# A change to a kernel

A Trainium2 kernel in raw Bass for eight cores. Each change is traced through the code before it is run; then its result is given, and at the end why.

## The inputs

From the reference program:

~~~python
D_MODEL = 1024
BATCH = 1
SEQ = 1024
DEPTH = 1
CHUNK = 64
HEAD_DIM = 64
D_MIX = D_MODEL
ROPE_THETA = 10000.0
NORM_EPS = 1e-6
SUBLN_EPS = 1e-5
NEG_INF = -1e30
SWA_WIDTH = D_MIX // 2
SWA_HEADS = SWA_WIDTH // HEAD_DIM
SWA_KV_HEADS = 2
SWA_GROUP = SWA_HEADS // SWA_KV_HEADS
SWA_WINDOW = 128
SWA_WINDOW_CHUNKS = SWA_WINDOW // CHUNK
DIFF_WIDTH = D_MIX - SWA_WIDTH
DIFF_HEADS = DIFF_WIDTH // (2 * HEAD_DIM)
Q_BLOCK = 128
Q_A = SWA_HEADS * HEAD_DIM
K_A = SWA_KV_HEADS * HEAD_DIM
V_A = SWA_KV_HEADS * HEAD_DIM
G_A = SWA_WIDTH
Q_B = DIFF_HEADS * 2 * HEAD_DIM
K_B = DIFF_HEADS * 2 * HEAD_DIM
V_B = DIFF_HEADS * 2 * HEAD_DIM
G_B = DIFF_WIDTH
IN_COLS = [Q_A, K_A, V_A, G_A, Q_B, K_B, V_B, G_B]
SPLITS = [int(v) for v in np.cumsum(IN_COLS)[:-1]]
D_IN = int(sum(IN_COLS))
kernel_name = "hymba_swa_sink_diffattn_gated_trunk"
_drawn_inputs = setup_inputs
def setup_inputs(seed: int = 0) -> dict:
    key = jax.random.key(seed)
    ks = jax.random.split(key, 12)
    f32 = jnp.float32
    x = jax.random.normal(ks[0], (BATCH, SEQ, D_MODEL), f32)
    norm_w = 1.0 + 0.02 * jax.random.normal(ks[1], (DEPTH, D_MODEL), f32)
    w_in = jax.random.normal(ks[2], (DEPTH, D_MODEL, D_IN), f32) * D_MODEL ** -0.5
    sinks = 0.5 * jax.random.normal(ks[3], (DEPTH, SWA_HEADS), f32)
    lambda_q1 = 0.1 * jax.random.normal(ks[4], (DEPTH, HEAD_DIM), f32)
    lambda_k1 = 0.1 * jax.random.normal(ks[5], (DEPTH, HEAD_DIM), f32)
    lambda_q2 = 0.1 * jax.random.normal(ks[6], (DEPTH, HEAD_DIM), f32)
    lambda_k2 = 0.1 * jax.random.normal(ks[7], (DEPTH, HEAD_DIM), f32)
    subln_w = 1.0 + 0.02 * jax.random.normal(ks[8], (DEPTH, 2 * HEAD_DIM), f32)
    w_o = jax.random.normal(ks[9], (DEPTH, D_MIX, D_MODEL), f32) * D_MIX ** -0.5
    final_norm_w = 1.0 + 0.02 * jax.random.normal(ks[10], (D_MODEL,), f32)
    return {"x": x, "norm_w": norm_w, "w_in": w_in, "sinks": sinks,
            "lambda_q1": lambda_q1, "lambda_k1": lambda_k1,
            "lambda_q2": lambda_q2, "lambda_k2": lambda_k2,
            "subln_w": subln_w, "w_o": w_o, "final_norm_w": final_norm_w}
def setup_inputs(seed=0):
    import zlib
    import numpy as np
    out = dict(_drawn_inputs(seed))
    spreads = {}
    factors = {'norm_w': 3.843,
     'sinks': 64.0,
     'lambda_k1': 5.688,
     'lambda_q2': 6.038,
     'subln_w': 25.096,
     'final_norm_w': 8.493}
    for name, (base, spread) in spreads.items():
        noise = np.random.default_rng([zlib.crc32(name.encode()), seed]).standard_normal(out[name].shape)
        drawn = base * np.exp(spread * noise) if base else spread * noise
        out[name] = __import__('jax').numpy.asarray(drawn.astype(out[name].dtype))
    for name, factor in factors.items():
        out[name] = (out[name] * factor).astype(out[name].dtype)
    return out
~~~

## The kernel

This version passes the check below. Parts that the changes do not touch are left out, as marked.

~~~python
from contextlib import ExitStack
import numpy as np
from concourse import mybir
F32 = mybir.dt.float32
F32R = mybir.dt.float32r
ALU = mybir.AluOpType
ACT = mybir.ActivationFunctionType
AX_X = mybir.AxisListType.X
NCORES = 8
P = 128
S = 1024
D = 1024
HD = 64
CHUNK = 64
KD = D // P
NS = S // P
HALF = 512
NB = 4
NG = 4
NKV = 2
NCHUNK = S // CHUNK
SCALE = HD ** -0.5
LAMBDA_INIT = 0.8 - 0.6
NORM_EPS = 1e-6
SUBLN_EPS = 1e-5
NEG = -1e30
FAR = 1e30
FREQS = HD // 2
QA, KA, VA, GA, QB, KB, VB, GB = 0, 512, 640, 768, 1280, 1792, 2304, 2816
A, B = 0, 1
OWN = NS
N_ROWS = NS + 1
NEAR = (3, 7)
PASS = KD // 2
ROPES = [("kb", t) for t in range(6)] + [("qb", 0), ("kb", 6), ("qa", 0), ("kb", 7), ("ka", 0), ("ka", 1)]
ROPE_NO = {r: n for n, r in enumerate(ROPES)}
WHOLE = ("gb",)
def make_plan():
    plan = []
    def splits(*kinds):
        plan.extend(("fetch" if piece[0] in WHOLE else "split", piece) for piece in kinds)
    plan += [("warm",)]
    splits(("kb", 0), ("x", 0), ("kb", 1), ("x", 1), ("kb", 2), ("x", 2), ("kb", 3), ("x", 3))
    plan += [("first", p) for p in range(KD // 2)]
    splits(("x", 4), ("x", 5), ("x", 6), ("x", 7))
    plan += [("square", 0), ("square", 1), ("square", 2), ("rope", ("kb", 0)), ("sum", ("kb", 0))]
    splits(("qb", 0))
    plan += [("rope", ("kb", 1)), ("sum", ("kb", 1))]
    splits(("qb", 1))
    plan += [("keys", 4, 0, KD), ("turn", ("kb", 0)), ("turned", ("kb", 0)), ("rope", ("kb", 2)), ("sum", ("kb", 2)),
             ("keys", 5, 0, KD // 2), ("turn", ("kb", 1)), ("keys", 5, KD // 2, KD)]
    splits(("qb", 2))
    plan += [("square", 3), ("turned", ("kb", 1))]
    splits(("qb", 3))
    plan += [("turn", ("kb", 2)), ("turned", ("kb", 2)), ("rope", ("kb", 3)), ("sum", ("kb", 3)), ("own", "qb", 0, 4)]
    splits(("qa", 0))
    plan += [("square", 4), ("rope", ("kb", 4)), ("sum", ("kb", 4)), ("turn", ("kb", 3)), ("turned", ("kb", 3))]
    splits(("qa", 1))
    plan += [("square", 5), ("keys", 6, 0, KD // 2), ("turn", ("kb", 4)), ("rope", ("kb", 5)), ("turned", ("kb", 4)), ("sum", ("kb", 5))]
    splits(("qa", 2))
    plan += [("square", 7), ("half",)]
    splits(("qa", 3))
    plan += [("keys", 6, KD // 2, KD), ("turn", ("kb", 5)), ("rope", ("qb", 0)), ("turned", ("kb", 5)), ("sum", ("qb", 0)), ("whole",)]
    splits(("ga", 0))
    plan += [("square", 6), ("rope", ("kb", 6)), ("sum", ("kb", 6))]
    splits(("ga", 1))
    plan += [("own", "qa", 0, 3), ("turn", ("qb", 0)), ("own", "qa", 3, 4), ("turned", ("qb", 0)), ("rope", ("qa", 0)),
             ("sum", ("qa", 0)), ("keys", 7, 0, KD // 2), ("turn", ("kb", 6)), ("turned", ("kb", 6)), ("wzero",)]
    splits(("ga", 2))
    plan += [("keys", 7, KD // 2, KD), ("turn", ("qa", 0)), ("rope", ("kb", 7)), ("sum", ("kb", 7))]
    splits(("ga", 3))
    plan += [("own", "ga", 0, 2), ("turn", ("kb", 7)), ("turned", ("qa", 0)), ("turned", ("kb", 7)), ("own", "ga", 2, 3)]
    splits(("kva", 0))
    plan += [("own", "ga", 3, 4)]
    splits(("kva", 1), ("gb", 0), ("gb", 1), ("gb", 2))
    plan += [("lamdot",), ("lamexp",), ("scores", 0), ("max", 0), ("gate", "ga"), ("exp", 0), ("lambda",), ("window", 0), ("norm", 0),
             ("scores", 1), ("weights", 0), ("max", 1), ("parted", 0), ("exp", 1), ("own", "gb", 0, 1), ("norm", 1)]
    splits(("h", 0), ("gb", 3))
    plan += [("scores", 2), ("weights", 1), ("window", 1), ("max", 2), ("parted", 1), ("exp", 2), ("norm", 2), ("rope", ("ka", 0)),
             ("rope", ("ka", 1)), ("scores", 3), ("weights", 2), ("own", "gb", 1, 2), ("max", 3), ("parted", 2), ("exp", 3),
             ("sum", ("ka", 0)), ("sum", ("ka", 1)), ("norm", 3), ("own", "gb", 2, 3), ("turn", ("ka", 0)), ("turn", ("ka", 1)),
             ("turned", ("ka", 0)), ("turned", ("ka", 1)), ("own", "gb", 3, 4), ("weights", 3), ("parted", 3)]
    plan += [("gate", "gb")]
    splits(("h", 1))
    plan += [("wscores", 0)]
    coming = {0: [("h", 2), ("h", 3)], 1: [("h", 4)], 2: [("vb", 0), ("h", 5)], 3: [("vb", 1), ("h", 6)], 4: [("h", 7)],
              5: [("wo", 6), ("vb", 2)], 6: [("wo", 7), ("vb", 3), ("wo", 0), ("wo", 1)], 7: [("wo", k) for k in (2, 3, 4, 5)]}
    windows = {0: [("wscores", 1), ("wsoftmax",), ("wexp", 0), ("wexp", 1)], 1: [("wnorm",), ("wparts",)], 2: [("wturn",)],
               3: [("wvalues",), ("gateturn",), ("wmix",)]}
    for g in range(2 * PASS):
        c, r = divmod(g, PASS)
        plan += [("gather", c, r)]
        if c == 1:
            plan += [("values", r)]
        if r == PASS - 1:
            plan += [("gathered", dt) for dt in range(c * PASS, (c + 1) * PASS)]
        plan += windows.get(g, [])
        splits(*coming[g])
    plan += [("values", dt) for dt in range(PASS, KD - 1)]
    plan += [("values", KD - 1), ("out", 0, 0, 3), ("headsum", 0), ("headsum", 1), ("gated",), ("subnorm", 0), ("subnorm", 1),
             ("out", 1, 0, 3), ("out", 2, 0, 3), ("mixturn", 0), ("out", 3, 0, 3), ("mixturn", 1)]
    plan += [("out", k, c, c + 1) for c in range(3) for k in range(NG, KD)] + [("result",)]
    return plan
PLAN = make_plan()
PIECES = [("rows", st[1]) if st[0] == "square" else st[1] for st in PLAN if st[0] in ("split", "fetch", "square")]
NP_ = len(PIECES)
NUMBER = {piece: n for n, piece in enumerate(PIECES)}
CONSTS_AT = NUMBER["kva", 0]
RAW_SLOTS = 5
EARLY_SLOTS = 8
IN_ROPE = [("x", 5), ("x", 6), ("x", 7)]
EARLY_PIECES = PIECES[:4]
EARLY = [(("kb", 0), 0, HALF), (("x", 0), 0, HALF // 2), (("x", 0), HALF // 2, HALF), (("kb", 0), HALF, D), (("x", 0), HALF, D)]
EARLY += [(piece, half * HALF, (half + 1) * HALF) for half in range(2) for piece in EARLY_PIECES[2:]]
TABLES_AT = len(EARLY_PIECES) + EARLY_SLOTS + len(IN_ROPE) - 1
WHOLE_SLOTS = 3
BEHIND = TABLES_AT + 1 + WHOLE_SLOTS
IN_WHOLE = PIECES[BEHIND - WHOLE_SLOTS:BEHIND]
NO_WAIT = [piece for piece in PIECES[len(EARLY_PIECES):BEHIND] if piece not in IN_ROPE and piece not in IN_WHOLE]
WHOLES = [piece for piece in PIECES if piece[0] in WHOLE]
WHOLE_NO = {piece: n for n, piece in enumerate(WHOLES)}
LATER = [n for n in range(BEHIND, NP_) if PIECES[n] not in WHOLES]
def raw_slot(n):
    return (LATER.index(n) - 1) % RAW_SLOTS
def raw_before(n):
    earlier = [m for m in (*range(len(EARLY_PIECES)), *LATER) if m < n and (m if m < BEHIND else raw_slot(m)) == raw_slot(n)]
    return PIECES[earlier[-1]] if earlier else None
def early_count(piece, column):
    return next(n for n, (p, first, last) in enumerate(EARLY) if p == piece and first <= column < last) + 1
WARM = 9
PARTED_BY_DVE = (0, 1, 2, 3)
OUT_SHARES = ((0, HALF, 4), (HALF, 3 * HALF // 2, 5), (3 * HALF // 2, D, 2))
STORES = ((0, 5 * D // 8), (5 * D // 8, D))
RINGED = ("qb", "qa", "ga", "kva", "h", "vb", "wo")
SCALED = ("x", "vb", "h")
IN_NEAR = [("wo", KD - 2), ("wo", KD - 1)]
RING = [piece for piece in PIECES if piece[0] in RINGED and piece not in IN_NEAR]
RING_NO = {piece: n for n, piece in enumerate(RING)}
FIRST_SLOTS, ALL_SLOTS = 5, 7
POOL_LO = []
KT_SLOTS = 2
def ring_slot(n):
    before = FIRST_SLOTS + KT_SLOTS
    if n < 2 * before:
        return n % before if n % before < FIRST_SLOTS else ALL_SLOTS + n % before - FIRST_SLOTS
    return (n - 2 * before + FIRST_SLOTS) % ALL_SLOTS
def ring_before(n):
    earlier = [m for m in range(n) if ring_slot(m) == ring_slot(n)]
    return earlier[-1] if earlier else None
def build(nc, pieces, norm_w, cos_t, sin_t, mask_t, wmask_t, sinks, lam_t, subln_w, final_w, x_own, out):
    with ExitStack() as ctx:
        def keep(name, shape, dt=F32, stack=ctx):
            return stack.enter_context(nc.sbuf_tensor(name, shape, dt))
# ... lines 154 to 230 left out
        ps = ctx.enter_context(nc.psum_tensor("ps", [P, 8, HALF], F32))
        def sem(name):
            return ctx.enter_context(nc.semaphore(name))
# ... lines 234 to 252 left out
        ring_used = sem("ring_used")
        evac_ok = sem("evac_ok")
        rope_cos_ok = sem("rope_cos_ok")
        rope_sin_ok = sem("rope_sin_ok")
        rope_ok = sem("rope_ok")
        turn_ok = sem("turn_ok")
        turn_hi = sem("turn_hi")
# ... lines 260 to 264 left out
        tanh_ok = sem("tanh_ok")
        silu_ok = sem("silu_ok")
        gate_ok = sem("gate_ok")
        scores_ok = sem("scores_ok")
# ... lines 269 to 318 left out
        SPLIT = [p for p in PIECES if p[0] != "rows" and p not in WHOLES]
# ... lines 320 to 324 left out
        assert sorted(plan_squares) == list(range(NS))
        turns = [st[1] for st in PLAN if st[0] == "turn"]
        turned_lo = [which for which in turns if which[0] in ("qa", "ka")]
        ropes = [st[1] for st in PLAN if st[0] == "rope"]
        assert ropes == ROPES
        def hi_count(piece):
            return plan_splits.index(piece) + 1
        def wait_split(eng, piece):
            if piece in EARLY_PIECES:
                eng.wait_ge(early_lo, early_count(piece, D - 1))
            elif piece in POOL_LO:
                eng.wait_ge(lo_pool, pool_pieces.index(piece) + 1)
            else:
                eng.wait_ge(lo_dve, dve_pieces.index(piece) + 1)
        def rows_count(t):
            return plan_squares.index(t) + 1
        part_used = []
        for st in PLAN:
            if st[0] == "own":
                part_used += [(st[1], p) for p in range(st[2], min(st[3], 3))]
            if st == ("window", 1):
                part_used.append(("kva", 0))
            if st[0] == "out" and st[1] < NG and st[3] == len(OUT_SHARES):
                part_used.append(("wo", st[1]))
        def released(piece):
            kind, p = piece
            if piece in part_used:
                return ring_used, part_used.index(piece) + 1
            if kind == "h":
                c, r = divmod(p, PASS)
                return (ahsum_ok, (c + 1) * PASS) if r == PASS - 1 else (gather_ok, c * (PASS - 1) + r + 1)
            if kind == "vb":
                return values_ok, 2 * p + 2
            return proj_ok, proj_count(("ka", 1) if kind == "kva" else (kind, 0))
        def ring_of(piece):
            slot = ring_slot(RING_NO[piece])
            if slot >= ALL_SLOTS:
                return ring_c[:, slot - ALL_SLOTS]
            return ring_a[:, slot] if slot < FIRST_SLOTS else ring_b[:, slot - FIRST_SLOTS]
        def parts_of(piece):
            kind, p = piece
            if kind == "kb":
                return [wkb[:, part, 2 * p:2 * p + 2, :].rearrange("p k c -> p (k c)") for part in range(2)]
            if kind == "x":
                side, first = slice(p // 4 * P, (p // 4 + 1) * P), 2 * (p % 4)
                return [x_pairs[:, :, part, first:first + 2, side].rearrange("p t k c -> p k t c") for part in range(2)]
            if piece in IN_NEAR:
                first = 4 * IN_NEAR.index(piece)
                return [x_pairs[:, NS // 2 - 1, part, first:first + 4, :].rearrange("p k c -> p (k c)") for part in range(2)]
            return [ring_of(piece)[:, part, :] for part in range(2)]
        def raw_of(piece):
            n = NUMBER[piece]
            if piece in IN_ROPE:
                return (rope_raw, rope_cos, rope_sin)[IN_ROPE.index(piece)][:].rearrange("p r c -> p (r c)")
            if piece in IN_WHOLE:
                return raw_whole[:, IN_WHOLE.index(piece), :]
            return raw_early[:, NO_WAIT.index(piece), :] if n < BEHIND else raw[:, raw_slot(n), :]
        def columns(piece, source, first, last):
            hi, lo = parts_of(piece)
            if piece[0] != "x":
                return source[:, first:last], hi[:, first:last], lo[:, first:last]
            block, tiles = first // HALF, slice(first % HALF // P, (last - 1) % HALF // P + 1)
            return (source[:, first:last].rearrange("p (t c) -> p t c", c=P), hi[:, block, tiles], lo[:, block, tiles])
        def scaled_runs(piece):
            runs = []
            for b in range(2):
                if piece[0] == "h":
                    tile = piece[1] % PASS + b * PASS
                    scale = rstd[:, tile:tile + 1]
                else:
                    k = 2 * (piece[1] % 4) + b
                    scale = nw[:, k:k + 1]
                runs.append((columns(piece, raw_of(piece), b * HALF, (b + 1) * HALF), scale))
            return runs
        def own_rows(part, k):
            return x_pairs[:, NS // 2 - 1, part, k, CHUNK:CHUNK + P]
        KEY_BANK = (0, 1, 2, 3, 5, 7, 1, 3)
        TURN_BANK = {("qb", 0): 6, ("kb", 6): 4, ("kb", 7): 6, ("qa", 0): 4, ("ka", 0): 7, ("ka", 1): 7}
        TURN_BANK.update({("kb", t): (6, 4)[t % 2] for t in range(6)})
        OWN_BANK = {"qb": 0, "qa": 2, "ga": 5, "gb": 6}
        WINDOW_BANK = 7
        GATHER_BANK = (2, 6, 7, 3)
        WSCORE_BANK = (0, 4)
        WTURN_BANK = (4, 5)
        WVALUES_BANK = (4, 5)
        GATE_BANK, O_BANK, MIX_BANK = 1, (0, 1), (6, 7)
        projections = [("kb", t) for t in range(NS // 2)]
        for st in PLAN:
            if st[0] == "keys" and st[3] == KD:
                projections.append(("kb", st[1]))
            if st[0] == "own" and st[3] == 4:
                projections.append((st[1], 0))
            if st[0] == "window":
                projections.append(("ka", st[1]))
        def proj_count(which):
            return projections.index(which) + 1
        def score_banks(h, m):
            first = 2 if m == 1 else 4 * (h % 2)
            return ps[:, first:first + 2, :].rearrange("p b c -> p (b c)")
        def turn_places(which):
            bank = ps[:, TURN_BANK[which], :]
            if which[0] == "kb":
                frames = slice(which[1] * P, (which[1] + 1) * P)
                yield kT[:, :, frames], None, bank.rearrange("p (h s) -> p h s", h=NB)
            elif which[0] == "ka":
                w = which[1]
                yield kaT[:, 0, w, :], kaT[:, 1, w, :], bank[:, w * P:(w + 1) * P]
            elif which[0] == "qb":
                yield q_b[:], None, bank.rearrange("p (h s) -> p h s", h=NB)
            else:
                for m in range(2):
                    rows, cols = slice(m * HD, (m + 1) * HD), slice(m * CHUNK, (m + 1) * CHUNK)
                    for level in range(2):
                        src = bank.rearrange("p (h l s) -> p h l s", h=4, l=2)[rows, :, level, :]
                        yield qabd[rows, 0, level, :, cols], qabd[rows, 1, level, :, cols], src
        def turn_count(which):
            return turns.index(("ka", 1) if which[0] == "ka" else which) + 1
        def pair_out(g):
            return ps[:, O_BANK[g], :].rearrange("p (h m e) -> p h m e", h=2, m=2)
        def wscore(w):
            banks = ps[:, WSCORE_BANK[w]:WSCORE_BANK[w] + 2, :]
            return banks.rearrange("p b (j m s) -> p (b j) m s", j=2, m=2)
        def mix_pair(g):
            return ps[:, MIX_BANK[g], 0:2 * P].rearrange("p (h s) -> p h s", h=2)
        def weights_of(h, part):
            turned = score_banks(h, 0).rearrange("p (t s) -> p t s", s=P)
            yield at_near[:, part, :, h].rearrange("p t l s -> p t (l s)"), turned[:, 0:NS // 2, :]
            yield at_far[:, part, :, h, :], turned[:, NS // 2:, CHUNK:]
        def ah_of(dt):
            return (ahT_even, ahT_odd)[dt % 2][:, dt // 2 % 2]
        def turned_rest(waits, eng, h):
            for i, ((hi, raw_), (lo, _)) in enumerate(zip(weights_of(h, 0), weights_of(h, 1))):
                waits.wait_ge(at_hi, 2 * h + i + 1)
                eng.tensor_tensor(lo, raw_, hi.bitcast(F32), ALU.subtract).then_inc(at_lo, 1)
        TERMS = ((0, 0), (0, 1), (1, 0))
        block = ctx.enter_context(nc.Block())
        @block.sync
        def _(sp):
# ... lines 463 to 482 left out
            for n, (piece, first, last) in enumerate(EARLY):
                cols = slice(first, last)
                sp.dma_start(raw[:, NUMBER[piece], cols], pieces[NUMBER[piece], :, cols]).then_inc(early_in[n], 16)
            for n in range(len(EARLY_PIECES), TABLES_AT):
                load(n)
            for dst, src in ((cos[:], cos_t), (sin[:], sin_t)):
                sp.dma_start(dst, src).then_inc(table_in, 16)
            for n in range(TABLES_AT, CONSTS_AT):
                load(n)
            for dst, src in ((lam_in[:], lam_t.broadcast_to([P, 4, HD])), (sink[:], sinks), (sub_w[:], subln_w.broadcast_to([P, P])),
                             (mask[:], mask_t), (wmask[:], wmask_t.broadcast_to([P, 2, 2]))):
                sp.dma_start(dst, src).then_inc(const_in, 16)
            for n in range(CONSTS_AT, NP_):
                load(n)
            sp.wait_ge(weights_ok, NB)
# ... lines 498 to 504 left out
        def _(pe):
            def own(kind, p0, p1):
                for p in range(p0, p1):
                    if kind in WHOLE:
                        w = WHOLE_NO[(kind, p)]
                        pe.wait_ge(whole_ok, 1)
                        pe.wait_ge(whole_in[w % WHOLE_SLOTS], 16 * (w // WHOLE_SLOTS + 1))
                        for k in (2 * p, 2 * p + 1):
                            mm = pe.matmul(ps[:, OWN_BANK[kind], :], x_whole[:, k, :],
                                           raw_whole[:, w % WHOLE_SLOTS, (k % 2) * HALF:(k % 2 + 1) * HALF],
                                           start=(k == 0), stop=(k == KD - 1))
                        mm.then_inc(proj_ok if p == 3 else ring_used, 1)
                        continue
                    wait_split(pe, (kind, p))
                    hi_lo = parts_of((kind, p))
                    for k in (2 * p, 2 * p + 1):
                        for n, (a, b) in enumerate(TERMS):
                            w = hi_lo[b][:, (k % 2) * HALF:(k % 2 + 1) * HALF]
                            mm = pe.matmul(ps[:, OWN_BANK[kind], :], own_rows(a, k), w,
                                           start=(k == 0 and n == 0), stop=(k == KD - 1 and n == 2))
                    mm.then_inc(proj_ok if p == 3 else ring_used, 1)
            def keys(t, k):
                for n, (a, b) in enumerate(TERMS):
                    mm = pe.matmul(ps[:, KEY_BANK[t], :], x_pairs[:, t % 4, a, k, t // 4 * P:(t // 4 + 1) * P], wkb[:, b, k, :],
                                   start=(k == 0 and n == 0), stop=(k == KD - 1 and n == 2))
                return mm
            pe.wait_ge(const_ok, 1)
            for st in PLAN:
                if st[0] == "warm":
                    for _ in range(WARM):
                        pe.matmul(ps[:, 7, 0:P], ident[:], ident[:], start=True, stop=True)
                if st[0] == "first":
                    p = st[1]
                    for k in (2 * p, 2 * p + 1):
                        for t in range(4):
                            if ("x", p) in EARLY_PIECES:
                                first = (k % 2) * HALF
                                pe.wait_ge(early_lo, max(early_count(("kb", p), first), early_count(("x", p), first + t * P)))
                            elif t == 0 and k % 2 == 0:
                                wait_split(pe, ("kb", p))
                                wait_split(pe, ("x", p))
                            mm = keys(t, k)
                            if k == KD - 1:
                                mm.then_inc(proj_ok, 1)
                if st[0] == "keys":
                    t = st[1]
                    if t > 5:
                        pe.wait_ge(evac_ok, ROPE_NO["kb", {6: 1, 7: 3}[t]] + 1)
                    for k in range(st[2], st[3]):
                        if t == 4 and k % 2 == 0:
                            wait_split(pe, ("x", 4 + k // 2))
                        mm = keys(t, k)
                        if k == KD - 1:
                            mm.then_inc(proj_ok, 1)
                if st[0] == "own":
                    if st[2] == 0:
                        if st[1] == "qb":
                            pe.wait_ge(evac_ok, ROPE_NO["kb", 0] + 1)
                        if st[1] == "qa":
                            pe.wait_ge(evac_ok, ROPE_NO["kb", 2] + 1)
                        if st[1] == "ga":
                            pe.wait_ge(evac_ok, ROPE_NO["kb", 4] + 1)
                        if st[1] == "gb":
                            pe.wait_ge(turn_hi, turns.index(("kb", 7)) + 1)
                    own(*st[1:])
                if st[0] == "window":
                    w = st[1]
                    if w == 0:
                        pe.wait_ge(evac_ok, ROPE_NO["qa", 0] + 1)
                    for k in range(KD):
                        if w == 0 and k % 4 == 0:
                            wait_split(pe, ("kva", k // 4))
                        hi_lo = parts_of(("kva", k // 4))
                        for n, (a, b) in enumerate(TERMS):
                            mm = pe.matmul(ps[:, WINDOW_BANK, w * 2 * P:(w + 1) * 2 * P], x_pairs[:, NS // 2 - 1, a, k, w * P:(w + 1) * P],
                                           hi_lo[b][:, (k % 4) * 2 * P:(k % 4 + 1) * 2 * P],
                                           start=(k == 0 and n == 0), stop=(k == KD - 1 and n == 2))
                        if w == 1 and k == 3:
                            mm.then_inc(ring_used, 1)
                    mm.then_inc(proj_ok, 1)
                if st[0] == "turn":
                    which = st[1]
                    n = turns.index(which)
                    pe.wait_ge(rope_ok, ROPE_NO[which] + 1)
                    bank = TURN_BANK[which]
                    if which in (("kb", 0), ("kb", 1), ("ka", 0)):
                        pass
                    elif which == ("qa", 0):
                        pe.wait_ge(turn_hi, turns.index(("kb", 6)) + 1)
                    elif which == ("ka", 1):
                        pass
                    else:
                        pe.wait_ge(turn_hi, n - 1)
                    if which[0] == "ka":
                        if which[1] == 0:
                            pe.wait_ge(evac_ok, ROPE_NO["ka", 1] + 1)
                        tr = pe.transpose(ps[:, bank, which[1] * P:(which[1] + 1) * P], k_a[:, which[1], :], ident[:])
                    else:
                        src = q_a[:] if which[0] == "qa" else rope_cos[:, ROPE_NO[which] % 2, :]
                        for h in range(4):
                            tr = pe.transpose(ps[:, bank, h * P:(h + 1) * P], src[:, h * P:(h + 1) * P], ident[:])
                    tr.then_inc(turn_ok, 1)
                if st[0] == "scores":
                    h = st[1]
                    if h == 0:
                        pe.wait_ge(turn_hi, turns.index(("kb", 7)) + 1)
                        pe.wait_ge(evac_ok, ROPE_NO["kb", 7] + 1)
                    if h == 1:
                        pe.wait_ge(turn_lo, turned_lo.index(("qa", 0)) + 1)
                        pe.wait_ge(silu_ok, 1)
                    if h >= 1:
                        pe.wait_ge(exp_ok, 2 * h)
                    if h >= 2:
                        pe.wait_ge(at_lo, 2 * (h - 1))
                    for c in range(0, S, HALF):
                        for m in range(2):
                            rows = slice(m * HD, (m + 1) * HD)
                            mm = pe.matmul(score_banks(h, m)[:, c:c + HALF], q_b[rows, h, :], kT[rows, h, c:c + HALF],
                                           start=True, stop=True)
                            if c + HALF == S:
                                mm.then_inc(scores_ok, 1)
                if st[0] == "weights":
                    h = st[1]
                    pe.wait_ge(joined_ok, h + 1)
                    for t in range(NS):
                        keys_t = slice(t * P, (t + 1) * P)
                        tr = pe.transpose(score_banks(h, 0)[:, keys_t], prob[:, h % 2, 0, keys_t], ident[:])
                    tr.then_inc(weights_ok, 1)
                if st[0] == "wscores":
                    w = st[1]
                    if w == 0:
                        pe.wait_ge(turn_hi, len(turns))
                        pe.wait_ge(turn_lo, len(turned_lo))
                    pe.wait_ge(at_lo, 2 * (NB - 1 + w))
                    for j in range(NG):
                        for a, parts in ((0, 2), (1, 1)):
                            mm = pe.matmul(wscore(w)[:, j, 0:parts, :], qabd[:, a, w, j, :], kaT[:, 0:parts, w, :],
                                           start=(a == 0 and j % 2 == 0), stop=(a == 1), skip_group_check=True)
                    mm.then_inc(wscores_ok, 1)
                if st[0] == "gather":
                    c, r = st[1:]
                    piece = ("h", c * PASS + r)
                    wait_split(pe, piece)
                    if (c, r) == (0, 0):
                        pe.wait_ge(at_lo, 2 * NB)
                    hi_lo = parts_of(piece)
                    for dt in range(c * PASS, (c + 1) * PASS):
                        bank = ps[:, GATHER_BANK[dt % PASS], :]
                        if r == 0 and dt == 1:
                            pe.wait_ge(silu_ok, 2)
                        if r == 0 and dt >= PASS:
                            pe.wait_ge(ah_hi, dt - PASS + 1)
                            pe.wait_ge(ah_lo, dt - PASS + 1)
                        for far in range(2):
                            first = far * HALF + dt % PASS * P
                            for n, (a, b) in enumerate(TERMS):
                                if far:
                                    dst = bank.rearrange("p (h l s) -> p h l s", h=NB, l=2)[:, :, B, :]
                                    weights = at_far[:, b, r]
                                else:
                                    dst, weights = bank, at_near[:, b, r].rearrange("p h l s -> p (h l s)")
                                mm = pe.matmul(dst, hi_lo[a][:, first:first + P], weights, start=(r == 0 and far == 0 and n == 0),
                                               stop=(r == PASS - 1 and far == 1 and n == 2))
                        if r == PASS - 1:
# ... lines 669 to 671 left out
                if st[0] == "values":
# ... lines 673 to 677 left out
                    if dt == 0:
                        pe.wait_ge(wmax_ok, 1)
                        pe.wait_ge(gateT_ok, 1)
                    weights = ring_of(("vb", dt // 2))
                    for h in range(NB):
                        first = (dt % 2) * HALF + h * P
                        for a, parts in ((0, 2), (1, 1)):
                            mm = pe.matmul(pair_out(h // 2)[:, h % 2, 0:parts, :], ah_of(dt)[:, a, h * P:(h + 1) * P],
                                           weights[:, 0:parts, first:first + P], start=(dt == 0 and h % 2 == 0 and a == 0),
                                           stop=(dt == KD - 1 and a == 1), skip_group_check=True)
                        if h == 1 and dt == KD - 1:
# ... lines 689 to 734 left out
        def _(act):
            chain = [0]
            def link(ins):
                chain[0] += 1
                ins.then_inc(act_chain, 1)
                act.wait_ge(act_chain, chain[0])
            def copy(out_, in_, scale=1.0):
                return nc.scalar.activation(out_, in_, ACT.Copy, scale=scale)
            def wait_raw(piece):
                n = NUMBER[piece]
                if n < BEHIND:
                    act.wait_ge(raw_early_in[n - len(EARLY_PIECES)], 16)
                else:
                    act.wait_ge(raw_in[raw_slot(n)], 16 * sum(m <= n and raw_slot(m) == raw_slot(n) for m in LATER))
                return raw_of(piece)
            for st in PLAN:
# ... lines 751 to 754 left out
                if st == ("split", EARLY_PIECES[0]):
                    act.wait_ge(norm_in, 16)
                    for n, (piece, first, last) in enumerate(EARLY):
                        act.wait_ge(early_in[n], 16)
                        src, hi, _ = columns(piece, raw[:, NUMBER[piece], :], first, last)
                        k = 2 * piece[1] + first // HALF
                        copy(hi, src, nw[:, k:k + 1] if piece[0] in SCALED else 1.0).then_inc(early_hi, 1)
                if st[0] == "split" and st[1] not in EARLY_PIECES:
# ... lines 763 to 766 left out
                    elif piece[0] in RINGED:
# ... lines 768 to 771 left out
                        if ring_slot(n) >= ALL_SLOTS and before is None:
                            held = NO_WAIT[EARLY_SLOTS // 2:]
                            act.wait_ge(lo_dve, max(dve_pieces.index(q) for q in held if q[0] != "rows") + 1)
                            act.wait_ge(square_ok, max([rows_count(q[1]) for q in held if q[0] == "rows"]))
                        if FIRST_SLOTS <= ring_slot(n) < ALL_SLOTS:
                            act.wait_ge(proj_ok, proj_count(("kb", NS - 1)))
                    if piece[0] in SCALED:
                        if piece == ("h", 0):
                            act.wait_ge(rstd_ok, max(rows_count(t) for t in range(NS)))
                        for (run, hi, _), scale in scaled_runs(piece):
                            ins = copy(hi, run, scale)
# ... lines 783 to 785 left out
                if st[0] == "square":
                    t = st[1]
                    src = wait_raw(("rows", t))
                    nc.scalar.activation(src, src, ACT.Square, accum_out=ss[:, t:t + 1]).then_inc(square_ok, 1)
                if st[0] == "rope":
                    which = st[1]
                    r = ROPE_NO[which]
                    t = which[1] if which[0] == "kb" else OWN if which[0] in ("qb", "qa") else NEAR[which[1]]
                    if t == OWN:
                        act.wait_ge(half_ok, 1)
                    else:
                        act.wait_ge(rstd_ok, rows_count(t))
                    if r == 0:
                        act.wait_ge(proj_ok, NS // 2)
                        act.wait_ge(lo_dve, dve_pieces.index(IN_ROPE[0]) + 1)
                    act.wait_ge(proj_ok, proj_count(("ka", 1) if which[0] == "ka" else which))
                    if r >= 2:
                        act.wait_ge(rope_ok, r - 1)
                    if which[0] == "ka":
                        w = which[1]
                        bank = ps[:, WINDOW_BANK, w * 2 * P:(w + 1) * 2 * P]
                        copy(v_a[:, w, :], bank[:, P:2 * P], rstd[:, t:t + 1])
                        copy(rope_raw[:, r % 2, 0:P], bank[:, 0:P], rstd[:, t:t + 1]).then_inc(evac_ok, 1)
                    else:
                        bank = KEY_BANK[which[1]] if which[0] == "kb" else OWN_BANK[which[0]]
                        copy(rope_raw[:, r % 2, :], ps[:, bank, :], rstd[:, t:t + 1]).then_inc(evac_ok, 1)
                if st[0] == "turned":
                    which = st[1]
                    act.wait_ge(turn_ok, turn_count(which))
                    if which == ("qa", 0):
                        act.wait_ge(wzero_ok, 1)
                    for hi, _, src in turn_places(which):
                        ins = copy(hi, src, -SCALE if which[0] == "qb" else 1.0)
                    ins.then_inc(turn_hi, 1)
                if st[0] == "lamexp":
                    act.wait_ge(lam_dot, 2)
                    nc.scalar.activation(lam_s[:, 2:4], lam_s[:, 0:2], ACT.Exp).then_inc(lam_exp, 1)
                if st[0] == "gate":
                    act.wait_ge(half_ok, 1)
                    act.wait_ge(proj_ok, proj_count((st[1], 0)))
                    dst = gate_a if st[1] == "ga" else gate_b
                    nc.scalar.activation(dst[:], ps[:, OWN_BANK[st[1]], :], ACT.Tanh, scale=half_rstd[:, 0:1]).then_inc(tanh_ok, 1)
                if st[0] == "exp":
                    h = st[1]
                    b = h % 2
                    if h >= 2:
                        act.wait_ge(weights_ok, h - 1)
                    for m in range(2):
                        act.wait_ge(max_ok, 2 * h + m + 1)
                        nc.scalar.activation(prob[:, b, m, :], score_banks(h, m), ACT.Exp, scale=-1.0, bias=low[:, b, m:m + 1],
                                             accum_out=rsum[:, b, m:m + 1]).then_inc(exp_ok, 1)
                if st[0] == "parted":
                    h = st[1]
                    act.wait_ge(weights_ok, h + 1)
# ... lines 840 to 906 left out
        def _(dve):
            chain = [0]
            def link(ins):
                chain[0] += 1
                ins.then_inc(dve_chain, 1)
                dve.wait_ge(dve_chain, chain[0])
            for st in PLAN:
                if st == ("split", EARLY_PIECES[0]):
                    for n, (piece, first, last) in enumerate(EARLY):
                        dve.wait_ge(early_hi, n + 1)
                        k = 2 * piece[1] + first // HALF
                        src, hi, lo = columns(piece, raw[:, NUMBER[piece], :], first, last)
                        if piece[0] in SCALED:
                            ins = nc.vector.scalar_tensor_tensor(out=lo, in0=src, scalar=nw[:, k:k + 1], in1=hi.bitcast(F32),
# ... lines 921 to 924 left out
                if st[0] == "split" and st[1] not in POOL_LO and st[1] not in EARLY_PIECES:
# ... lines 926 to 929 left out
                    if piece[0] in SCALED:
                        if piece == ("h", 0):
                            dve.wait_ge(rstd_ok, max(rows_count(t) for t in range(NS)))
                        for (run, run_hi, run_lo), scale in scaled_runs(piece):
                            ins = nc.vector.scalar_tensor_tensor(out=run_lo, in0=run, scalar=scale,
# ... lines 935 to 937 left out
                    ins.then_inc(lo_dve, 1)
                if st[0] == "rope":
                    which = st[1]
                    r = ROPE_NO[which]
                    t = which[1] if which[0] == "kb" else OWN if which[0] in ("qb", "qa") else NEAR[which[1]]
                    width = P if which[0] == "ka" else HALF
                    pairs = 2 * width // HD
                    if r == 0:
                        dve.wait_ge(table_in, 32)
                        dve.wait_ge(lo_dve, dve_pieces.index(IN_ROPE[-1]) + 1)
                    dve.wait_ge(evac_ok, r + 1)
                    if r >= 2 and ROPES[r - 2][0] in ("qb", "kb"):
                        dve.wait_ge(turn_ok, turns.index(ROPES[r - 2]) + 1)
                    if r >= 2:
# ... lines 952 to 961 left out
                if st[0] == "sum":
                    which = st[1]
                    r = ROPE_NO[which]
                    width = P if which[0] == "ka" else HALF
                    by_cos = rope_cos[:, r % 2, 0:width]
                    dve.wait_ge(rope_cos_ok, r + 1)
                    dve.wait_ge(rope_sin_ok, r + 1)
                    dst = by_cos if which[0] in ("qb", "kb") else q_a[:] if which[0] == "qa" else k_a[:, which[1], :]
                    nc.vector.tensor_tensor(dst, by_cos, rope_sin[:, r % 2, 0:width], ALU.add).then_inc(rope_ok, 1)
                if st[0] == "turned" and st[1] in turned_lo:
                    which = st[1]
                    dve.wait_ge(turn_hi, turn_count(which))
                    for hi, lo, src in turn_places(which):
                        ins = nc.vector.tensor_tensor(lo, src, hi.bitcast(F32), ALU.subtract)
                    ins.then_inc(turn_lo, 1)
                if st[0] == "lamdot":
                    dve.wait_ge(const_in, 16 * 5)
                    for j in range(2):
# ... lines 980 to 982 left out
                    nc.vector.tensor_scalar(neg_sink[:], sink[:], -1.0, None, ALU.mult)
                if st[0] == "lambda":
                    dve.wait_ge(lam_exp, 1)
                    link(nc.vector.tensor_tensor(lam_s[:, 4:5], lam_s[:, 2:3], lam_s[:, 3:4], ALU.subtract))
# ... lines 987 to 993 left out
                if st[0] == "half":
# ... lines 995 to 999 left out
                    nc.vector.tensor_scalar(half_rstd[:], rstd[:, OWN:OWN + 1], 0.5, None, ALU.mult).then_inc(half_ok, 1)
                if st[0] == "gate":
                    g = ("ga", "gb").index(st[1])
                    dst = (gate_a, gate_b)[g]
                    dve.wait_ge(tanh_ok, g + 1)
                    nc.vector.scalar_tensor_tensor(out=dst[:], in0=dst[:], scalar=1.0, in1=ps[:, OWN_BANK[st[1]], :],
                                                   op0=ALU.add, op1=ALU.mult).then_inc(silu_ok, 1)
                if st[0] == "max":
                    h = st[1]
                    b = h % 2
# ... lines 1010 to 1012 left out
                    for m in range(2):
                        dve.wait_ge(scores_ok, 2 * h + m + 1)
                        by_chunk = score_banks(h, m).rearrange("p (c s) -> p c s", s=CHUNK)
                        nc.vector.tensor_tensor_reduce(out=by_chunk, in0=by_chunk, in1=hidden, scale=1.0, scalar=FAR, op0=ALU.add,
                                                       op1=ALU.min, accum_out=low[:, b, m:m + 1]).then_inc(max_ok, 1)
                if st[0] == "norm":
                    h = st[1]
                    b = h % 2
# ... lines 1021 to 1027 left out
                    nc.vector.scalar_tensor_tensor(out=prob[:, b, 0, :], in0=prob[:, b, 1, :], scalar=weight[:, b:b + 1],
                                                   in1=prob[:, b, 0, :], op0=ALU.mult, op1=ALU.add).then_inc(joined_ok, 1)
                if st[0] == "parted" and st[1] in PARTED_BY_DVE:
                    h = st[1]
                    turned_rest(dve, nc.vector, h)
                if st[0] == "wsoftmax":
                    for w in range(2):
                        dve.wait_ge(wsecond_ok, w + 1)
                        for c in range(2):
                            own = slice(c * CHUNK, (c + 1) * CHUNK)
                            ins = nc.vector.scalar_tensor_tensor(out=wprob[:, w, :, own], in0=wscore(w)[:, :, 0, own],
                                                                 scalar=wmask[:, w, c:c + 1], in1=wprob[:, w, :, own],
# ... lines 1040 to 1118 left out
        def _(pool):
            chain = [0]
            def link(ins):
                chain[0] += 1
                ins.then_inc(pool_chain, 1)
                pool.wait_ge(pool_chain, chain[0])
            def inverse_root(root, mean, sums, scale, eps, done):
                link(nc.gpsimd.tensor_scalar(mean, sums, scale, eps, ALU.mult, ALU.add))
                nc.gpsimd.tensor_tensor(root, mean, minus_half[:, 0:root.shape[1]], ALU.pow).then_inc(done, 1)
# ... lines 1128 to 1131 left out
            for st in PLAN:
# ... lines 1133 to 1141 left out
                if st[0] == "gate":
                    g = ("ga", "gb").index(st[1])
                    pool.wait_ge(silu_ok, g + 1)
                    if g == 0:
                        nc.gpsimd.tensor_scalar(gate_a[:], gate_a[:], half_rstd[:, 0:1], None, ALU.mult).then_inc(gate_ok, 1)
# ... lines 1147 to 1174 left out
def rotary_tables():
    inv_freq = (1.0 / (np.float32(10000.0) ** (np.arange(0, HD, 2, dtype=np.float32) / np.float32(HD)))).astype(np.float32)
    freqs = np.arange(S, dtype=np.float32)[:, None] * inv_freq[None, :]
    c, s = (f(freqs.astype(np.float64)).astype(np.float32) for f in (np.cos, np.sin))
    return c, np.stack([-s, s], axis=1)
def chunk_rows(*chunks):
    return np.concatenate([np.arange(c * CHUNK, (c + 1) * CHUNK) for c in chunks])
def own_rows_of(core):
    return chunk_rows(core, NCHUNK - 1 - core)
def key_chunks(core):
    a, b = core, NCHUNK - 1 - core
    before_a = a - 1 if a > 0 else a + 1
    first = [c for c in range(NCHUNK // 2) if c not in (a, before_a)] + [before_a, a]
    rest = [c for c in range(NCHUNK // 2, NCHUNK) if c not in (b - 1, b)]
    return first + rest[:NCHUNK // 2 - 2] + [b, b - 1]
def core_masks(core):
    a, b = core, NCHUNK - 1 - core
    mask = np.zeros((2, CHUNK, NCHUNK), np.float32)
    slots = np.array(key_chunks(core))
    again = (slots < NCHUNK // 2) & (np.arange(NCHUNK) >= NCHUNK // 2)
    mask[A, :, (slots > a) | again] = FAR
    mask[B, :, (slots > b) | again] = FAR
    mask = mask.reshape(P, NCHUNK)
    wmask = np.zeros((1, 2, 2), np.float32)
    if a == 0:
        wmask[0, A, 0] = NEG
    return mask, wmask
# ... lines 1202 to 1210 left out
    def blocks(a):
        return a.transpose(1, 0, 2).reshape(P, D)
# ... lines 1213 to 1227 left out
def kernel(x, norm_w, w_in, sinks, lambda_q1, lambda_k1, lambda_q2, lambda_k2, subln_w, w_o, final_norm_w):
# ... lines 1229 to 1233 left out
    for core in range(NCORES):
        own = own_rows_of(core)
# ... lines 1236 to 1252 left out
    args = [nc.dram_tensor(name, a.shape, F32, kind="ExternalInput").ap() for name, a in maps[0].items()]
    args.append(nc.dram_tensor("out", (P, D), F32, kind="ExternalOutput").ap())
# ... lines 1255 to 1257 left out
    for core in range(NCORES):
# ... lines 1259 to 1261 left out
~~~

## The check

Each version is built for the chip and then run in the instruction-level simulator with its race detector on. The run must end, and the outputs must be finite and agree with the reference within bounds. A version can fail by a data race, a semaphore race, a deadlock, NaN or inf, wrong values, a read of memory that it has not written, or a refusal by the build. The simulator fills memory that was never written with NaN and refuses most reads of bytes that still belong to an earlier tile.

## Change 1, to the kernel above

~~~diff
--- before.py
+++ after.py
@@ -69,15 +69,16 @@
     splits(("ga", 2))
     plan += [("keys", 7, KD // 2, KD), ("turn", ("qa", 0)), ("rope", ("kb", 7)), ("sum", ("kb", 7))]
     splits(("ga", 3))
-    plan += [("own", "ga", 0, 2), ("turn", ("kb", 7)), ("turned", ("qa", 0)), ("turned", ("kb", 7)), ("own", "ga", 2, 3)]
-    splits(("kva", 0))
-    plan += [("own", "ga", 3, 4)]
-    splits(("kva", 1), ("gb", 0), ("gb", 1), ("gb", 2))
-    plan += [("lamdot",), ("lamexp",), ("scores", 0), ("max", 0), ("gate", "ga"), ("exp", 0), ("lambda",), ("window", 0), ("norm", 0),
-             ("scores", 1), ("weights", 0), ("max", 1), ("parted", 0), ("exp", 1), ("own", "gb", 0, 1), ("norm", 1)]
-    splits(("h", 0), ("gb", 3))
-    plan += [("scores", 2), ("weights", 1), ("window", 1), ("max", 2), ("parted", 1), ("exp", 2), ("norm", 2), ("rope", ("ka", 0)),
-             ("rope", ("ka", 1)), ("scores", 3), ("weights", 2), ("own", "gb", 1, 2), ("max", 3), ("parted", 2), ("exp", 3),
+    plan += [("own", "ga", 0, 2), ("turn", ("kb", 7)), ("turned", ("kb", 7)), ("turned", ("qa", 0))]
+    plan += [("lamdot",), ("lamexp",), ("scores", 0), ("max", 0), ("own", "ga", 2, 4)]
+    splits(("kva", 0), ("gb", 0), ("gb", 1), ("gb", 2))
+    plan += [("exp", 0), ("gate", "ga"), ("lambda",), ("own", "gb", 0, 1), ("norm", 0), ("scores", 1), ("weights", 0), ("max", 1),
+             ("parted", 0), ("exp", 1), ("window", 0), ("norm", 1)]
+    splits(("kva", 1))
+    splits(("gb", 3))
+    plan += [("scores", 2), ("weights", 1), ("window", 1), ("max", 2), ("parted", 1), ("exp", 2), ("norm", 2)]
+    splits(("h", 0))
+    plan += [("rope", ("ka", 0)), ("rope", ("ka", 1)), ("scores", 3), ("weights", 2), ("own", "gb", 1, 2), ("max", 3), ("parted", 2), ("exp", 3),
              ("sum", ("ka", 0)), ("sum", ("ka", 1)), ("norm", 3), ("own", "gb", 2, 3), ("turn", ("ka", 0)), ("turn", ("ka", 1)),
              ("turned", ("ka", 0)), ("turned", ("ka", 1)), ("own", "gb", 3, 4), ("weights", 3), ("parted", 3)]
     plan += [("gate", "gb")]
@@ -105,7 +106,7 @@
 PIECES = [("rows", st[1]) if st[0] == "square" else st[1] for st in PLAN if st[0] in ("split", "fetch", "square")]
 NP_ = len(PIECES)
 NUMBER = {piece: n for n, piece in enumerate(PIECES)}
-CONSTS_AT = NUMBER["kva", 0]
+CONSTS_AT = NUMBER["ga", 3]
 RAW_SLOTS = 5
 EARLY_SLOTS = 8
 IN_ROPE = [("x", 5), ("x", 6), ("x", 7)]
@@ -401,7 +402,7 @@
         KEY_BANK = (0, 1, 2, 3, 5, 7, 1, 3)
         TURN_BANK = {("qb", 0): 6, ("kb", 6): 4, ("kb", 7): 6, ("qa", 0): 4, ("ka", 0): 7, ("ka", 1): 7}
         TURN_BANK.update({("kb", t): (6, 4)[t % 2] for t in range(6)})
-        OWN_BANK = {"qb": 0, "qa": 2, "ga": 5, "gb": 6}
+        OWN_BANK = {"qb": 0, "qa": 2, "ga": 7, "gb": 6}
         WINDOW_BANK = 7
         GATHER_BANK = (2, 6, 7, 3)
         WSCORE_BANK = (0, 4)
@@ -563,11 +564,13 @@
                         if st[1] == "qa":
                             pe.wait_ge(evac_ok, ROPE_NO["kb", 2] + 1)
                         if st[1] == "ga":
-                            pe.wait_ge(evac_ok, ROPE_NO["kb", 4] + 1)
+                            pe.wait_ge(evac_ok, ROPE_NO["kb", 5] + 1)
                         if st[1] == "gb":
                             pe.wait_ge(turn_hi, turns.index(("kb", 7)) + 1)
                     own(*st[1:])
                 if st[0] == "window":
+                    if st[1] == 0:
+                        pe.wait_ge(silu_ok, 1)
                     w = st[1]
                     if w == 0:
                         pe.wait_ge(evac_ok, ROPE_NO["qa", 0] + 1)
@@ -611,7 +614,6 @@
                         pe.wait_ge(evac_ok, ROPE_NO["kb", 7] + 1)
                     if h == 1:
                         pe.wait_ge(turn_lo, turned_lo.index(("qa", 0)) + 1)
-                        pe.wait_ge(silu_ok, 1)
                     if h >= 1:
                         pe.wait_ge(exp_ok, 2 * h)
                     if h >= 2:
~~~

### Trace

1. The diff, hunk by hunk.
 - Plan: ("turned", kb 7) now precedes ("turned", qa 0). lamdot, lamexp, ("scores", 0) and ("max", 0) come before ("own","ga",2,4). The kva, gb and h splits move. ("exp", 0) precedes the gate, ("own","gb",0,1) precedes ("norm", 0), and ("window", 0) follows ("exp", 1).
 - `CONSTS_AT` becomes `NUMBER["ga", 3]`: the constant loads are issued earlier on the SP queue.
 - `OWN_BANK["ga"]` goes from 5 to 7.
 - The PE wait for "ga" becomes evac_ok of kb 5.
 - Window 0 on PE gains `silu_ok >= 1`.
 - Scores 1 loses `silu_ok >= 1`.

2. Bank 7's users in PE order: the warm-up, keys 5 (`KEY_BANK[5]` = 7), own ga, window 0 and 1, turns ka 0 and ka 1, then gather. Is keys 5 evacuated before ga writes? The rope of kb 5 reads `ps[:, 7]` and increments evac_ok. `ROPE_NO["kb",5]` = 5, so the wait is for 6. ROPES order is kb 0 to 5, qb 0, kb 6, qa 0, kb 7, ka 0, ka 1; evac_ok is incremented only by ACT in that order, so 6 means that kb 5 is out. Closed. ACT emits ("rope", kb 5) well before own ga, with no dependency on ga, so the wait is met.

3. Bank 5's other users: keys 4 (`KEY_BANK[4]` = 5) and `score_banks(1,0)`, which is banks 4 and 5. Scores 0 uses banks 0,1 and, for m = 1, banks 2,3. Scores 1 previously needed the silu wait because ga sat in bank 5. With ga in bank 7, is another access hidden behind the deleted wait? Bank 4 held qa's turn, read by ACT (turn_hi) and by DVE (turn_lo); the kept `turn_lo` wait covers the DVE, and the DVE waits turn_hi for that turn first. Bank 5's keys 4 were evacuated under evac_ok 5; scores 0 waits for evac_ok of kb 7. Banks 2,3 for m = 1 are guarded by `exp_ok >= 2`. Closed.

4. Scores 0 banks: 0 (qb), 1 (keys 6... `KEY_BANK[6]` = 1), 2 (qa), 3 (keys 7). The wait is evac_ok of kb 7 = 10, covering qb (7), kb 6 (8), qa (9) and kb 7. The operands q_b and kT need turn_hi up to kb 7.

5. The order of turned. `turns` follows the plan's "turn" entries: kb 0 to 5, qb 0, kb 6, qa 0, kb 7, ka 0, ka 1, so indices qa 0 = 8 and kb 7 = 9. turn_hi is incremented by ACT in "turned" order. Before, qa 0 came ninth (turn_hi 9) and kb 7 tenth (10). Now kb 7's increment brings turn_hi to 9 and qa 0's brings it to 10. Who waits with which count?
 - DVE ("turned", qa 0): `turn_hi >= turn_count(qa 0)`; `turns.index` is 8, so the count is 9. That count is now met by kb 7's copy, before ACT has written qabd's hi for qa 0.
 - The DVE then reads `hi.bitcast(F32)` of `qabd[rows, 0, level, :, cols]` and bank 4.
 Does another wait order the DVE after ACT? The printed block has `dve.wait_ge(turn_hi, turn_count(which))` only. turn_ok is not waited on here. So after kb 7's copy the DVE may run `tensor_tensor(lo, src, hi...)` while ACT has not done its four copies.

6. Is the plan order of "turn" perhaps also changed? The diff leaves ("turn", qa 0) before ("rope", kb 7), and ("turn", kb 7) after ("own","ga",0,2). `turns` is built from `st[0] == "turn"` entries, so qa 0 stays at 8. `turned_lo` filters turns on kind only. Count check from the plan's turn entries: kb 0, kb 1, kb 2, kb 3, kb 4, kb 5, qb 0, kb 6, qa 0, kb 7. Turned entries: kb 0, kb 1, kb 2, kb 3, kb 4, kb 5, qb 0, kb 6, then formerly qa 0, kb 7. The mismatch is real: slot 9 is kb 7 now.

7. Can the DVE be held late by its own stream? Its plan order before ("turned", qa 0): the sum of kb 7, then split ga 3. ACT in order: split ga 3's hi copies, turned kb 7 (wait turn_ok 10, one copy, turn_hi = 9), then turned qa 0 (turn_ok 9 already met, wzero_ok, eight copies across m and level with two yields... in fact four yields, one `copy(hi)` each, the last incrementing turn_hi to 10). The DVE becomes free after split ga 3's lo and then waits for turn_hi 9. It is released exactly when kb 7's copy completes, at which moment ACT begins the qa 0 copies. The four DVE subtractions then run beside the four ACT copies. The DVE's read of qabd hi has no ordering with ACT's write of it: a read after write with nothing between. Both engines also read bank 4 in the same 32-partition quadrants; the Trainium skill's page on PSUM says that ScalarE-read with VectorE-read on one bank and quadrant raises the collision, reads against reads included.

8. Could the race detector see an order through some other semaphore? The DVE has since observed rope and evac counts, none of which follow ACT's qa 0 copies, as those copies come last in ACT's order here. No later DVE wait precedes the subtraction. Not closed. wzero_ok also bears on never-written bytes: the zeros may have been put in qabd by another engine, so the hi read finds zeros or stale data; the memset lines are partly left out.

9. Other turn_hi waiters. PE scores 0 wants `turns.index(kb 7)+1` = 10, which now means kb 7 and qa 0 both: stronger, safe. gb wants 10 likewise. PE turn kb 7 waits `turn_hi >= n - 1` = 8: eight turned entries through kb 6 precede, unchanged. `TURN_BANK[kb 7]` = 6, last used by qb 0. Fine. ("turn", qa 0) waits index of kb 6 + 1 = 8, unchanged.

10. Remaining places. Window 0 waits `silu_ok >= 1`: gate ga on DVE stands before window in the plan, needing tanh, needing own ga; no PE step after window is needed. Gate's tanh reads bank 7 through `OWN_BANK`, and silu_ok closes it. The retained evac wait of qa 0 is met.

11. `proj_ok` order: projections are rebuilt from the plan, with ga at its new place and window 0 later; only PE increments it and matmuls complete in program order, as the skill's TensorE page states. `ring_used`'s `part_used` is also derived from the plan; ("window", 1) still follows own gb 0, but gb's first three parts increment ring_used as well, and `part_used` appends them in plan order. Matching.

12. Deadlock by the ACT order: exp 0 waits for max 0, which is before it on DVE; scores 0 precedes own ga 2,4 on PE and needs turn_hi 10, produced by ACT before kva's split. The ga 3 split is before both. No cycle in the printed lines. `load` for the constants is left out in part; lamdot waits const_in 80, issued before ga 3, so no dependence on later slots is added there.

13. Weighing: the deciding fault is certain in the order graph on every schedule: `turn_hi >= 9` is met by kb 7's copy while the DVE reads qabd hi and bank 4 for qa 0. It occurs before scores, so it would be met before any wrong value is compared. The forecast is a data race on qabd's hi part between ACT's copy and the DVE's subtract, with a bank 4 conflict beside it.

Verdict before the run: it fails with a data race (chance of passing: 4 in 100).

### Result

The version failed with a data race.

~~~text
PsumBankConflict: PSUM bank conflict (core 0): DVE READ(ps) and the earlier Activation READ(ps) both use PSUM bank 4, partitions 0-31, and nothing orders them: the earlier instruction is Activation instruction #66 and engine DVE is only synchronized with Activation instructions through #64.
Prior Instruction I-1280 : ACT Activation out=[dt.float32r@qabd_set+512:[[2048, 64], [128, 4], [1, 64]]] in=[dt.float32@ps_set+2112:[[4096, 64], [128, 4], [1, 64]], 0, 1, 0] func=ActivationFunctionType.Copy 
Current Instruction I-1644 : DVE TensorTensor wait:S[turn_hi]>=9 out=[dt.float32r@qabd_set+1024:[[2048, 64], [128, 4], [1, 64]]] in=[dt.float32@ps_set+2048:[[4096, 64], [128, 4], [1, 64]], dt.float32@qabd_set:[[2048, 64], [128, 4], [1, 64]]] op=AluOpType.subtract 
~~~

## Trying a fix

Step 5 found it. Engine DVE's `turn_hi` >= 9 (I-1644) now counts `("kb", 7)`'s copy, while Activation I-1280 still reads `("qa", 0)`'s bank 4. The DVE count must follow the "turned" order; the other `turn_hi` waits stay sufficient, as step 9 shows.

~~~diff
--- before.py
+++ after.py
@@ -441,4 +441,7 @@
         def turn_count(which):
             return turns.index(("ka", 1) if which[0] == "ka" else which) + 1
+        turned_order = [st[1] for st in PLAN if st[0] == "turned"]
+        def turned_count(which):
+            return turned_order.index(("ka", 1) if which[0] == "ka" else which) + 1
         def pair_out(g):
             return ps[:, O_BANK[g], :].rearrange("p (h m e) -> p h m e", h=2, m=2)
@@ -973,5 +976,5 @@
                 if st[0] == "turned" and st[1] in turned_lo:
                     which = st[1]
-                    dve.wait_ge(turn_hi, turn_count(which))
+                    dve.wait_ge(turn_hi, turned_count(which))
                     for hi, lo, src in turn_places(which):
                         ins = nc.vector.tensor_tensor(lo, src, hi.bitcast(F32), ALU.subtract)
~~~

The DVE now waits for 10 at `("qa", 0)`, which only the last of its ACT copies supplies; both `ka` entries keep 12, so bank 7 stays safe. Those copies need only `turn_ok` and `wzero_ok`, so no cycle appears. The remaining risk is a second fault hidden behind the first: constants load earlier and `exp` 0 precedes the gate, and buffers in left-out lines may share space. That risk is moderate, and a pass is more likely. Chance of passing: 77 in 100.

The patched version passed the check.

The pass confirms that the count of 10, on which `turned_count` makes the DVE wait at `("qa", 0)`, orders the reported pair; the patched version was not run on a chip. The patch cures the fault, keeps the new plan order, adds no further wait and gives up no part of the change. PE's waits at `("scores", 0)` and `("own", "gb", 0, 1)` still ask for 10, though 9 now covers `("kb", 7)`. That is excess order, not a fault.

## Why change 1 failed

A count on `turn_hi` names a step by its place in the order of the increments, and ACT increments in the order of the "turned" entries. `turn_count` takes its number from the "turn" entries instead, which is right for `turn_ok`. Before the change the two orders agreed, so one number served both semaphores. On a chip (not run), the Trainium skill's PSUM page says two engines' reads of one bank and quadrant at the same time raise `PSUM_COLLISION` and mostly return wrong data, and `hi` could be read early.

The trace in hindsight. The forecast was right; steps 5 to 7 decided it with count 9. Step 3 is false: "the DVE waits turn_hi for that turn first". Its count 9 is kb 7's increment, as step 5 finds. Step 3's "Bank 5's other users" also leaves out `score_banks(3, 0)`, `wscore(1)`, `WTURN_BANK`, `WVALUES_BANK` and the second entry of `OUT_SHARES`. Step 2's list of bank 7's users leaves out `MIX_BANK`, whose second entry is 7. Step 9 is false: "which now means kb 7 and qa 0 both: stronger"; in the old order 10 already meant both. Its conclusion that these waits are safe holds. Step 8's "zeros or stale data" rests partly on left-out lines. Step 12's "left out in part" is false of the constants: their five `dma_start` calls are printed, and only `load`, issued ahead of them, is left out. The bank 4 conflict named in steps 7 and 13 is the pair reported; the `qabd` read is the same fault. The patched version has neither. The first result settles step 8's doubt: no other semaphore ordered them. The pass of the patched version bears out steps 10 to 12 as far as the check reaches: the moved gate, windows and constant loads hid no second fault that it reports.

To carry over. When a plan's steps are reordered and one list's index supplies the count that another engine waits for, compare the order of the increments with the order of that list, entry by entry.
